# A change to a kernel

A Trainium2 kernel in Tile for eight cores. Each change is traced through the code before it is run; then its result is given, and at the end why.

## The inputs

From the reference program:

~~~python
D_MODEL = 1024
BATCH = 1
SEQ = 1024
DEPTH = 1
HEAD_DIM = 64
GRID_W = 64
NA_HEADS = 8
NA_KH_MAX = 8
NA_KW = 16
NA_QCB = NA_KW
NA_SPAN = 2 * NA_KW
SW_HEADS = 8
SW_KV_HEADS = 2
SW_WINDOW = 128
SW_BLOCK = 128
T5_BUCKETS = 32
T5_MAX_DIST = 128
FFN_HIDDEN = -(-8 * D_MODEL // (3 * 256)) * 256
A_W = NA_HEADS * HEAD_DIM
B_QW = SW_HEADS * HEAD_DIM
B_KVW = SW_KV_HEADS * HEAD_DIM
IN_WIDTHS = [A_W, A_W, A_W, B_QW, B_KVW, B_KVW, D_MODEL, D_MODEL]
IN_WIDTH = sum(IN_WIDTHS)
IN_SPLITS = list(np.cumsum(IN_WIDTHS)[:-1])
RMS_EPS = 1e-6
NEG_INF = -1e30
kernel_name = "hybrid_natten_swa_gated_encoder_block"
_drawn_inputs = setup_float32
def setup_float32(seed: int = 0) -> dict:
    key = jax.random.key(0)
    ks = jax.random.split(key, 18)
    f32 = jnp.float32
    def w(k, shape, fan_in):
        return jax.random.normal(k, shape, f32) * fan_in ** -0.5
    def gain(k, shape):
        return 1.0 + 0.05 * jax.random.normal(k, shape, f32)
    return {
        "x": jax.random.normal(ks[0], (BATCH, SEQ, D_MODEL), f32),
        "norm_mix": gain(ks[1], (DEPTH, D_MODEL)),
        "w_in": w(ks[2], (DEPTH, D_MODEL, IN_WIDTH), D_MODEL),
        "q_norm_a": gain(ks[3], (DEPTH, HEAD_DIM)),
        "k_norm_a": gain(ks[4], (DEPTH, HEAD_DIM)),
        "rpb_a": 0.1 * jax.random.normal(ks[5], (DEPTH, 2 * NA_KH_MAX - 1, 2 * NA_KW - 1, NA_HEADS), f32),
        "q_norm_b": gain(ks[6], (DEPTH, HEAD_DIM)),
        "k_norm_b": gain(ks[7], (DEPTH, HEAD_DIM)),
        "sink_b": 1.0 + 0.5 * jax.random.normal(ks[8], (DEPTH, SW_HEADS), f32),
        "t5_table": 0.1 * jax.random.normal(ks[9], (T5_BUCKETS, SW_HEADS), f32),
        "w_branch_a": w(ks[10], (DEPTH, A_W, D_MODEL), A_W),
        "w_branch_b": w(ks[11], (DEPTH, B_QW, D_MODEL), B_QW),
        "w_out": w(ks[12], (DEPTH, D_MODEL, D_MODEL), D_MODEL),
        "norm_ffn": gain(ks[13], (DEPTH, D_MODEL)),
        "w_gate": w(ks[14], (DEPTH, D_MODEL, FFN_HIDDEN), D_MODEL),
        "w_up": w(ks[15], (DEPTH, D_MODEL, FFN_HIDDEN), D_MODEL),
        "w_down": w(ks[16], (DEPTH, FFN_HIDDEN, D_MODEL), FFN_HIDDEN),
    }
def setup_float32(seed=0):
    import zlib
    import numpy as np
    out = dict(_drawn_inputs(seed))
    spreads = {}
    factors = {'norm_mix': 5.489,
     'q_norm_a': 8.0,
     'k_norm_a': 8.0,
     'rpb_a': 6.878,
     'q_norm_b': 8.0,
     'k_norm_b': 8.0,
     'sink_b': 8.0,
     't5_table': 8.0,
     'norm_ffn': 6.508}
    for name, (base, spread) in spreads.items():
        noise = np.random.default_rng([zlib.crc32(name.encode()), seed]).standard_normal(out[name].shape)
        drawn = base * np.exp(spread * noise) if base else spread * noise
        out[name] = __import__('jax').numpy.asarray(drawn.astype(out[name].dtype))
    for name, factor in factors.items():
        out[name] = (out[name] * factor).astype(out[name].dtype)
    return out
def setup_inputs():
    return {k: jnp.asarray(v).astype(jnp.bfloat16) for k, v in setup_float32(0).items()}
~~~

## The kernel

This version passes the check below.

~~~python
import numpy as np
import ml_dtypes
import concourse.bass as bass
from concourse import mybir
BF = mybir.dt.bfloat16
F16 = mybir.dt.float16
F32 = mybir.dt.float32
AF = mybir.ActivationFunctionType
ALU = mybir.AluOpType
AX = mybir.AxisListType
ALL = ("core_a", "core_b", "hbm")
GROUPS = [list(range(8))]
NEG = -1e30
EPS = 1e-6
SPAN = [0, 8, 24, 32]
TYPE = [0, 1, 1, 2]
NRING = 24
HOLD = 5
def input_shard_spec():
    return {
        "x": (None, ALL, None),
        "rpb_a": (None, None, None, ALL),
        "sink_b": (None, ALL),
        "t5_table": (None, ALL),
    }
def _t5_onehot():
    rel = np.arange(-128, 129)
    half, max_exact = 16, 8
    ret = (rel > 0).astype(np.int32) * half
    n = np.abs(rel)
    large = max_exact + (np.log(np.maximum(n, 1) / max_exact) / np.log(128 / max_exact) * (half - max_exact)).astype(np.int32)
    large = np.minimum(large, half - 1)
    bucket = ret + np.where(n < max_exact, n, large)
    oh = np.zeros((33, 512), np.float32)
    oh[32] = NEG
    for i, b in enumerate(bucket):
        oh[b, 127 + i] = 1.0
        oh[32, 127 + i] = 0.0
    return oh.astype(ml_dtypes.bfloat16)
def kernel(tc, ins, outs):
    nc = tc.nc
    ET = mybir.EngineType
    pid = nc.partition_id()
    out = outs[0][0]
    x = ins["x"][0]
    w_in = ins["w_in"][0]
    c_onehot = nc.inline_tensor(_t5_onehot(), name="c_onehot")
    c_neg = nc.inline_tensor(np.full((16, 3 * 15 * 32), NEG, np.float32).astype(ml_dtypes.bfloat16), name="c_neg")
    c_ident = nc.inline_tensor(np.eye(128, dtype=np.float16), name="c_ident")
    sel_np = np.zeros((2, 64, 4, 2, 32), np.float32)
    for j in range(4):
        for r in range(2):
            for c in range(32):
                sel_np[r, SPAN[j] + c, j, r, c] = 1.0
    cb_np = np.concatenate([np.eye(128), np.eye(128)[::-1], sel_np.reshape(128, 256)], axis=1)
    c_b = nc.inline_tensor(cb_np.astype(ml_dtypes.bfloat16), name="c_b")
    rskew = nc.dram_tensor("rskew", [3, 16, 15, 32], BF)
    tbrow = nc.dram_tensor("tbrow", [1, 512], BF)
    with tc.sbuf_pool(name="const", bufs=1) as cp, \
         tc.sbuf_pool(name="work", bufs=2) as wp, \
         tc.sbuf_pool(name="ring", bufs=1) as rp, \
         tc.psum_pool(name="ps", bufs=1) as pp, \
         tc.manual_schedule(engines={ET.PE, ET.Activation, ET.DVE, ET.Pool, ET.SP}):
        def ps(tag, shape=(128, 512), dt=F32):
            return pp.tile(list(shape), dt, tag=tag, bufs=2, name="ps_" + tag)
        def f32t():
            return wp.tile([128, 512], F32, tag="f4", bufs=4, name="f4")
        nc.scalar.preload_act_table_set("natural_log_exp_and_others")
        nc.scalar.dma_start(out=rskew.ap().rearrange("a b c d -> (a b c d)").rearrange("(p f) -> p f", p=16), in_=c_neg[:, :])
        x_own = cp.tile([128, 1024], BF, name="x_own")
        nc.sync.dma_start(out=x_own[:], in_=x)
        wv = w_in.rearrange("(k p) c -> p k c", p=128)
        kv = pid // 4
        wq = [cp.tile([128, 8, 128], BF, name=f"wq{i}") for i in range(3)]
        for i, offs in enumerate(((pid * 64, pid * 64 + 1536), (pid * 64 + 512, kv * 64 + 2048), (kv * 64 + 2176, pid * 64 + 1024))):
            if i == 2:
                rt = ins["rpb_a"][0, 0:1, 0:1, 0:1]
                def src(off, ap):
                    return bass.AP(tensor=rt.tensor, offset=rt.offset + off, ap=ap)
                def dst(off, ap):
                    return bass.AP(tensor=rskew.ap().tensor, offset=off, ap=ap)
                TS = 16 * 480
                nc.sync.dma_start(out=dst(TS, [[481, 16], [32, 15], [1, 16]]), in_=src(7, [[0, 16], [31, 15], [1, 16]]))
                nc.sync.dma_start(out=dst(8 * 480, [[481, 8], [32, 15], [1, 16]]), in_=src(7, [[0, 8], [31, 15], [1, 16]]))
                nc.sync.dma_start(out=dst(2 * TS + 8, [[481, 9], [32, 15], [1, 16]]), in_=src(7, [[0, 9], [31, 15], [1, 16]]))
                nc.sync.dma_start(out=dst(0, [[32, 15], [480, 8], [1, 16]]), in_=src(15, [[31, 15], [-1, 8], [1, 16]]))
                nc.sync.dma_start(out=dst(2 * TS + 9 * 480 + 16, [[32, 15], [480, 7], [1, 16]]), in_=src(6, [[31, 15], [-1, 7], [1, 16]]))
            for h, off in enumerate(offs):
                nc.sync.dma_start(out=wq[i][:, :, h * 64:(h + 1) * 64], in_=wv[:, :, bass.ds(off, 64)])
        ident = cp.tile([128, 128], F16, name="ident")
        nc.scalar.dma_start(out=ident[:], in_=c_ident[:, :])
        g_rows = cp.tile([16, 128], BF, name="g_rows")
        nc.scalar.dma_start(out=g_rows[0:8], in_=ins["norm_mix"][0].rearrange("(k p) -> k p", p=128))
        nc.scalar.dma_start(out=g_rows[8:16], in_=ins["norm_ffn"][0].rearrange("(k p) -> k p", p=128))
        cb = cp.tile([128, 512], BF, name="cb")
        identb, flip, sel = cb[:, 0:128], cb[:, 128:256], cb[:, 256:512].rearrange("p (j c) -> p j c", j=4)
        onehot = cp.tile([33, 512], BF, name="onehot")
        t5 = cp.tile([33, 1], BF, name="t5")
        nc.scalar.dma_start(out=onehot[:], in_=c_onehot[:, :])
        gains = cp.tile([128, 2], BF, name="gains")
        sink = cp.tile([128, 1], BF, name="sink")
        hTo = [cp.tile([128, 2, 128], F16, name=f"hTo{h}") for h in range(4)]
        hT = [cp.tile([128, 8, 2, 128], F16, tag=f"big{h}", name=f"hT{h}") for h in range(4)]
        wgi = rp.tile([128, 8, 256], BF, tag="ring", bufs=NRING, name="wgi")
        with tc.collective(replica_groups=GROUPS, shared_outs=[h[:] for h in hT], sems=4) as cc:
            nc.gpsimd.dma_start(out=t5[0:32], in_=ins["t5_table"][:, :])
            warm = cp.tile([128, 512], BF, name="warm")
            nc.vector.memset(warm[:], 0.0)
            eps1 = cp.tile([128, 1], F32, name="eps1")
            nc.vector.memset(eps1[:], EPS)
            nc.vector.memset(t5[32:33], 1.0)
            blk64 = cp.tile([128, 128], BF, name="blk64")
            nc.vector.memset(blk64[:], 0.0)
            for h in range(2):
                nc.vector.memset(blk64[h * 64:(h + 1) * 64, h * 64:(h + 1) * 64], 1.0 / 64)
            ones = cp.tile([128, 128], BF, name="ones")
            nc.vector.memset(ones[:], 1.0 / 1024)
            bias_r = cp.tile([128, 2, 3, 384], BF, tag="br", name="bias_r")
            nc.vector.memset(bias_r[:], NEG)
            def warm_up(n):
                for _ in range(n):
                    w_ps = ps("s")
                    nc.tensor.matmul(w_ps[:], lhsT=warm[:, 0:128], rhs=warm[:], start=True, stop=True)
            ss = cp.tile([128, 2], F32, name="ss")
            junk = wp.tile([128, 1024], BF, tag="junk", bufs=1, name="junk")
            nc.scalar.activation(junk[:, 0:512], x_own[:, 0:512], AF.Square, accum_out=ss[:, 0:1])
            nc.vector.tensor_tensor_reduce(out=junk[:, 512:1024], in0=x_own[:, 512:1024], in1=x_own[:, 512:1024], scale=1.0, scalar=0.0,
                                           op0=ALU.mult, op1=ALU.add, accum_out=ss[:, 1:2])
            ssb = cp.tile([128, 1], F32, name="ssb")
            nc.vector.tensor_scalar(out=ssb[:], in0=ss[:, 1:2], scalar1=1.0 / 1024, scalar2=EPS, op0=ALU.mult, op1=ALU.add)
            rx = cp.tile([128, 1], F32, name="rx")
            nc.scalar.activation(rx[:], ss[:, 0:1], AF.Ln, bias=ssb[:], scale=1.0 / 1024)
            nc.scalar.activation(rx[:], rx[:], AF.Exp, scale=-0.5)
            ho = wp.tile([128, 1024], F16, tag="x", bufs=5, name="ho")
            warm_up(8)
            gt_ps = ps("tp", (128, 16), F16)
            g16 = cp.tile([16, 128], F16, name="g16")
            nc.vector.tensor_copy(g16[:], g_rows[:])
            nc.tensor.transpose(gt_ps[:], g16[:], ident[0:16, 0:16])
            gT = cp.tile([128, 16], F16, name="gT")
            nc.vector.tensor_copy(gT[:], gt_ps[:])
            g_mix, g_ffn = gT[:, 0:8], gT[:, 8:16]
            nc.vector.tensor_scalar(out=ho[:, 0:512], in0=x_own[:, 0:512], scalar1=rx[:], scalar2=None, op0=ALU.mult)
            nc.scalar.activation(ho[:, 512:1024], x_own[:, 512:1024], AF.Copy, scale=rx[:])
            sent = []
            for h in range(4):
                if h % 2 == 0:
                    tp = ps("tp", (128, 4, 128), F16)
                    for k in range(4):
                        nc.tensor.transpose(tp[:, k], ho[:, (2 * h + k) * 128:(2 * h + k + 1) * 128], ident[:])
                nc.vector.tensor_tensor(out=hTo[h][:], in0=tp[:, 2 * (h % 2):2 * (h % 2) + 2], in1=g_mix[:, 2 * h:2 * h + 2].unsqueeze(2).to_broadcast([128, 2, 128]), op=ALU.mult)
                d = hT[h][:].rearrange("p r k t -> p r (k t)")
                inc = cc.remote_dma_broadcast_einops(d, hTo[h][:].rearrange("p k t -> p (k t)"), remote_sem=cc.sems[h], repeat="R p f -> S p R f")
                sent.append((d, inc))
            tb_ps = ps("o")
            nc.tensor.matmul(tb_ps[0:1, :], lhsT=t5[:], rhs=onehot[:], start=True, stop=True)
            tb_sb = cp.tile([1, 512], BF, name="tb_sb")
            nc.scalar.copy(tb_sb[:], tb_ps[0:1, :])
            warm_up(5)
            for h, (d, inc) in enumerate(sent):
                cc.wait_inc(cc.sems[h], inc, acquire=[d])
        nc.gpsimd.dma_start(out=tbrow[:, :], in_=tb_sb[:])
        for i, (n, p0) in enumerate((("q_norm_a", 0), ("k_norm_a", 0), ("q_norm_b", 64), ("k_norm_b", 64))):
            nc.gpsimd.dma_start(out=gains[p0:p0 + 64, i % 2:i % 2 + 1], in_=ins[n][0].rearrange("(p o) -> p o", o=1))
        nc.gpsimd.dma_start(out=sink[:], in_=ins["sink_b"][0:1, 0:1].to_broadcast([128, 1]))
        nc.gpsimd.dma_start(out=cb[:], in_=c_b[:, :])
        bias_f = cp.tile([128, 384], BF, name="bias_f")
        for r in range(16):
            if r == 8:
                nc.sync.dma_start(out=wgi[:], in_=wv[:, :, bass.ds(pid * 256 + 2304, 256)])
                nc.sync.dma_start(out=bias_f[:], in_=bass.AP(tensor=tbrow.ap().tensor, offset=0, ap=[[1, 128], [1, 384]]))
            g, rs = r // 8, min(max(r - 4, 0), 8)
            c0 = (rs - 4 * g) * 32
            p0 = (r - 8 * g) * 16
            nc.sync.dma_start(out=bias_r[p0:p0 + 16, g, :, c0:c0 + 256],
                              in_=dst((rs - r + 7) * 32, [[480, 16], [TS, 3], [1, 256]]))
        bias_b = cp.tile([128, 384], BF, name="bias_b")
        gain = cp.tile([128, 1], F32, name="gain")
        nc.vector.scalar_tensor_tensor(out=gain[:], in0=gains[:, 0:1], scalar=-0.125, in1=gains[:, 1:2], op0=ALU.mult, op1=ALU.mult)
        nsink = cp.tile([128, 1], F32, name="nsink")
        nc.vector.tensor_scalar(out=nsink[:], in0=sink[:], scalar1=-1.0, scalar2=None, op0=ALU.mult)
        sb_mid = [cp.tile([128, 385], F32, name=f"sb_mid{i}") for i in range(3)]
        sb_end = [cp.tile([128, 257], F32, name=f"sb_end{i}") for i in range(2)]
        for s in sb_mid:
            nc.vector.tensor_copy(s[:, 384:385], nsink[:])
        for s in sb_end:
            nc.vector.tensor_copy(s[:, 256:257], nsink[:])
        def ring(shape, src_ap, name, hold=False):
            t_ = rp.tile(shape, BF, tag="ring", bufs=NRING, name=name)
            if hold:
                nc.vector.memset(t_[0:1, 0:1, 0:1], 0.0)
            nc.sync.dma_start(out=t_[:], in_=src_ap)
            return t_
        wab = []
        wba_v = ins["w_branch_a"][0].rearrange("(h d) n -> d h n", d=64)
        wbb_v = ins["w_branch_b"][0].rearrange("(h d) n -> d h n", d=64)
        for i in range(4):
            t_ = rp.tile([128, 2, 1024], BF, tag="ring", bufs=NRING, name="wab")
            nc.sync.dma_start(out=t_[0:64], in_=wba_v[:, 2 * i:2 * i + 2])
            nc.sync.dma_start(out=t_[64:128], in_=wbb_v[:, 2 * i:2 * i + 2])
            wab.append(t_)
        wo_v = ins["w_out"][0].rearrange("(k p) n -> p k n", p=128)
        wo = [ring([128, 2, 1024], wo_v[:, 2 * i:2 * i + 2], "wo") for i in range(4)]
        wg_v = ins["w_gate"][0].rearrange("(k p) n -> p k n", p=128)
        wu_v = ins["w_up"][0].rearrange("(k p) n -> p k n", p=128)
        wd_v = ins["w_down"][0].rearrange("(k p) n -> p k n", p=128)
        ffn_w = []
        def load_ffn(j):
            gt = ring([128, 8, 256], wg_v[:, :, j * 256:(j + 1) * 256], "gt", j == HOLD)
            ut = ring([128, 8, 256], wu_v[:, :, j * 256:(j + 1) * 256], "ut")
            ffn_w.append((gt, ut))
        for j in range(HOLD):
            load_ffn(j)
        qT = cp.tile([128, 1024], F16, name="qT")
        kT = cp.tile([128, 1024], F16, name="kT")
        qv = qT[0:64].rearrange("p (g j r c) -> p g j r c", g=2, j=4, r=8)
        kvw = kT[0:64].rearrange("p (r c) -> p r c", c=64)
        v_a = cp.tile([128, 4, 4, 64], BF, name="v_a")
        v_t = cp.tile([128, 8, 128], BF, name="v_t")
        pjs, rss, sqs = {}, {}, {}
        def mm_qk(h, i, ks=range(8)):
            if (h, i) not in pjs:
                pjs[h, i] = ps("s" if (h, i) == (1, 0) else "pj")
            for k in ks:
                nc.tensor.matmul(pjs[h, i][:], lhsT=wq[i][:, k], rhs=hT[k // 2][:, 4 * h:4 * h + 4, k % 2], start=(k == 0), stop=(k == 7))
        def sq_qk(h, i):
            sq = wp.tile([128, 512], BF, tag="sq", bufs=3, name="sq")
            nc.scalar.activation(sq[:], pjs[h, i][:], AF.Square)
            sqs[h, i] = sq
        def ms_qk(h, i):
            ms = ps("tp")
            nc.tensor.matmul(ms[:], lhsT=blk64, rhs=sqs[h, i][:], start=True, stop=True)
            ln = f32t()
            nc.scalar.activation(ln[:], ms[:], AF.Ln, bias=eps1[:])
            rs = f32t()
            nc.scalar.activation(rs[:], ln[:], AF.Exp, scale=-0.5)
            rss[h, i] = rs
        def nm_qk(h, i):
            pj, rs = pjs[h, i], rss[h, i]
            if i:
                nc.vector.scalar_tensor_tensor(out=kT[:, h * 512:(h + 1) * 512], in0=pj[:], scalar=gain[:], in1=rs[:], op0=ALU.mult, op1=ALU.mult)
            else:
                nc.vector.tensor_tensor(out=qT[64:128, h * 512:(h + 1) * 512], in0=pj[64:128], in1=rs[64:128], op=ALU.mult)
        def nm_qa(h):
            pj, rs = pjs[h, 0], rss[h, 0]
            nc.vector.tensor_tensor(out=qv[:, h], in0=pj[0:64].rearrange("p (r j c) -> p j r c", r=8, j=4),
                                    in1=rs[0:64].rearrange("p (r j c) -> p j r c", r=8, j=4), op=ALU.mult)
        pvs = {}
        def mm_v(t):
            if t % 4 == 0:
                pvs[t // 4] = ps("o", (128, 4, 128))
            for k in range(8):
                nc.tensor.matmul(pvs[t // 4][:, t % 4], lhsT=hT[k // 2][:, t, k % 2], rhs=wq[2][:, k], start=(k == 0), stop=(k == 7))
        def ev_v(t):
            (nc.vector.tensor_copy if t < 4 else nc.scalar.copy)(v_t[:, t:t + 4], pvs[t // 4][:])
        def mm_sel(G):
            pv = ps("tp")
            for g in range(G, G + 2):
                for j in range(4):
                    for r2 in range(2):
                        c = (g - G) * 256 + j * 64
                        nc.tensor.matmul(pv[r2 * 64:(r2 + 1) * 64, c:c + 64], lhsT=sel[:, j], rhs=v_t[:, 2 * g + r2, 64:128], start=True, stop=True)
            nc.scalar.copy(v_a[:, G:G + 2], pv[:].rearrange("p (g j d) -> p g j d", g=2, j=4))
        OT = cp.tile([128, 8, 128], BF, name="OT")
        OTf = OT[:].rearrange("p s t -> p (s t)")
        blk = {}
        def st_score(kind, n):
            s_ps = ps("s")
            if kind == "a":
                g, j = n // 4, n % 4
                nk = ne = 384
                nc.tensor.matmul(s_ps[:, 0:nk], lhsT=qT[0:64, n * 128:(n + 1) * 128],
                                 rhs=kvw[:, 4 * g:4 * g + nk // 32, SPAN[j]:SPAN[j] + 32], start=True, stop=True)
                s = wp.tile([128, 384], F32, tag="s", bufs=2, name="s")
                bias, init = bias_r[:, g, TYPE[j], 0:nk], 1e30
                vs = [v_a[:, g + c, j] for c in range(3)]
            else:
                lo, hi = max(0, n - 1), min(8, n + 2)
                nk = (hi - lo) * 128
                ne = nk + 1
                b0 = (lo - n + 1) * 128
                nc.tensor.matmul(s_ps[:, 0:nk], lhsT=qT[64:128, n * 128:(n + 1) * 128], rhs=kT[64:128, lo * 128:hi * 128], start=True, stop=True)
                s = sb_end[n // 7] if n in (0, 7) else sb_mid[n % 3]
                bias, init = bias_b[:, b0:b0 + nk], nsink[:]
                vs = [v_t[:, lo + c, 0:64] for c in range(hi - lo)]
            blk[kind, n] = (s_ps, s, bias, init, nk, ne, vs)
        def st_exp(kind, n):
            s_ps, s, bias, init, nk, ne, vs = blk[kind, n]
            m = wp.tile([128, 1], F32, tag="m", bufs=4, name="m")
            nc.vector.tensor_tensor_reduce(out=s[:, 0:nk], in0=s_ps[:, 0:nk], in1=bias, scale=1.0, scalar=init,
                                           op0=ALU.add, op1=ALU.min, accum_out=m[:])
            p = wp.tile([128, 385], F16, tag="p", bufs=4, name="p")
            sm = wp.tile([128, 1], F32, tag="sm", bufs=4, name="sm")
            nc.scalar.activation(p[:, 0:ne], s[:, 0:ne], AF.Exp, bias=m[:], scale=-1.0, accum_out=sm[:])
            blk[kind, n] = [p, nk, vs, sm]
        def st_rec(kind, n):
            sm = blk[kind, n][3]
            rs = wp.tile([128, 1], F32, tag="rs", bufs=4, name="rs")
            nc.vector.reciprocal(rs[:], sm[:])
            blk[kind, n][3] = rs
        def st_norm(kind, n):
            p, nk, vs, rs = blk[kind, n]
            pn = wp.tile([128, 384], F16, tag="pn", bufs=3, name="pn")
            nc.vector.tensor_scalar(out=pn[:, 0:nk], in0=p[:, 0:nk], scalar1=rs[:], scalar2=None, op0=ALU.mult)
            blk[kind, n] = [pn, nk, vs]
        tps = {}
        def st_pt(i):
            bl = steps[i]
            tp = ps("tp", (128, 6, 128), F16)
            pT = wp.tile([128, 6, 128], F16, tag="pT", bufs=2, name="pT")
            w = 0
            for kn in bl:
                pn, nk, vs = blk[kn][:3]
                blk[kn] = (pn, nk, vs, pT, w)
                for c in range(nk // 128):
                    nc.tensor.transpose(tp[:, w + c], pn[:, c * 128:(c + 1) * 128], ident[:])
                w += nk // 128
            tps[i] = (tp, pT, w)
        def st_ev(i):
            tp, pT, w = tps[i]
            if i % 2:
                nc.scalar.copy(pT[:, 0:w], tp[:, 0:w])
            else:
                nc.vector.tensor_copy(pT[:, 0:w], tp[:, 0:w])
        o_of = {}
        def st_o(i):
            for kind, n in steps[i]:
                if n % 4 == 0:
                    o_of[kind, n // 4] = ps("o")
            todo = [(c, kn) for c in range(3) for kn in steps[i]]
            if len({kind for kind, n in steps[i]}) == 1:
                todo.sort(key=lambda u: u[1])
            for c, (kind, n) in todo:
                pn, nk, vs, pT, w = blk[kind, n]
                o = o_of[kind, n // 4][0:64] if kind == "a" else o_of[kind, n // 4][64:128]
                if c < len(vs):
                    nc.tensor.matmul(o[:, (n % 4) * 128:(n % 4 + 1) * 128], lhsT=vs[c], rhs=pT[:, w + c], start=(c == 0), stop=(c == len(vs) - 1))
        def st_ot(kind, n):
            h = n // 4
            o = o_of[kind, h][0:64] if kind == "a" else o_of[kind, h][64:128]
            if n % 2:
                n0 = n % 4 - 1
                if kind == "a":
                    nc.vector.tensor_copy(OTf[0:64, h * 512:(h + 1) * 512].rearrange("p (r j c) -> p j r c", r=8, j=4)[:, n0:n0 + 2],
                                          o.rearrange("p (j r c) -> p j r c", j=4, r=8)[:, n0:n0 + 2])
                else:
                    nc.scalar.copy(OTf[64:128, (n - 1) * 128:(n + 1) * 128], o[:, n0 * 128:(n0 + 2) * 128])
        egs = [cp.tile([128, 8, 128], F16, name=f"egs{i}") for i in range(2)]
        eg = cp.tile([128, 2, 8, 128], F16, name="eg")
        gp_of = {}
        def st_gate(q):
            u, k = q // 8, q % 8
            i, h = u // 2, u % 2
            if k == 0:
                gp_of[u] = ps("pj")
            nc.tensor.matmul(gp_of[u][:], lhsT=wgi[:, k, i * 128:(i + 1) * 128], rhs=hT[k // 2][:, 4 * h:4 * h + 4, k % 2], start=(k == 0), stop=(k == 7))
        def st_tanh(u):
            i, h = u // 2, u % 2
            nc.scalar.activation(egs[i][:, 4 * h:4 * h + 4], gp_of[u][:].rearrange("p (s t) -> p s t", s=4), AF.Tanh, scale=0.5)
        def send_gate(cc, i):
            return cc.remote_dma_broadcast_einops(eg[:, i], egs[i][:], remote_sem=cc.sems[i], rearrange="R p S t -> S p R t")
        for p in range(4):
            for h, i in ((0, 0), (0, 1), (1, 0)):
                mm_qk(h, i, (2 * p, 2 * p + 1))
        steps = [[("b", 0)], [("b", 1)], [("b", 2)]] + [[("a", i), ("b", i + 3)] for i in range(5)] + [[("a", 5), ("a", 6)], [("a", 7)]]
        gq = [0]
        def gates(n):
            for _ in range(n):
                if gq[0] < 32:
                    st_gate(gq[0])
                    gq[0] += 1
                    if gq[0] % 8 == 0 and gq[0] > 8:
                        st_tanh(gq[0] // 8 - 1)
        def negate(g):
            nc.vector.tensor_scalar(out=bias_r[:, g], in0=bias_r[:, g], scalar1=-1.0, scalar2=None, op0=ALU.mult)
        def scores(n):
            for kn in steps[n] if n < len(steps) else []:
                st_score(*kn)
        def normalize(n):
            for st in (st_rec, st_norm):
                for kn in steps[n] if 0 <= n < len(steps) else []:
                    st(*kn)
        orecv = wp.tile([128, 8, 128], BF, tag="x", bufs=5, name="orecv")
        with tc.collective(replica_groups=GROUPS, shared_outs=[eg[:, 0], eg[:, 1], orecv[:]], sems=3) as cc:
            negate(0)
            sq_qk(0, 0)
            sq_qk(0, 1)
            ms_qk(0, 0)
            mm_v(0)
            ms_qk(0, 1)
            for t in range(1, 4):
                mm_v(t)
            nm_qk(0, 0)
            nm_qa(0)
            ev_v(0)
            nm_qk(0, 1)
            sq_qk(1, 0)
            mm_v(4)
            mm_v(5)
            bb_ps = ps("tp")
            nc.tensor.matmul(bb_ps[:, 0:384], lhsT=flip, rhs=bias_f[:], start=True, stop=True)
            nc.vector.tensor_scalar(out=bias_b[:], in0=bb_ps[:, 0:384], scalar1=-1.0, scalar2=None, op0=ALU.mult)
            mm_qk(1, 1, range(4))
            ms_qk(1, 0)
            scores(0)
            mm_qk(1, 1, range(4, 8))
            sq_qk(1, 1)
            st_exp(*steps[0][0])
            nm_qk(1, 0)
            nm_qa(1)
            mm_v(6)
            mm_v(7)
            ms_qk(1, 1)
            scores(1)
            st_exp(*steps[1][0])
            gates(8)
            normalize(0)
            nm_qk(1, 1)
            scores(2)
            st_exp(*steps[2][0])
            st_pt(0)
            ev_v(4)
            normalize(1)
            negate(1)
            mm_sel(0)
            st_ev(0)
            mm_sel(2)
            st_tanh(0)
            st_pt(1)
            scores(3)
            incs = {}
            for n in range(3, 12):
                for kn in steps[n] if n < len(steps) else []:
                    st_exp(*kn)
                normalize(n - 1)
                if n - 2 < len(steps):
                    st_ev(n - 2)
                scores(n + 1)
                gates(2)
                if n - 3 < len(steps):
                    st_o(n - 3)
                gates(2)
                if n - 1 < len(steps):
                    st_pt(n - 1)
                if 0 <= n - 3 < len(steps):
                    for kn in steps[n - 3]:
                        st_ot(*kn)
                for i in range(2):
                    if gq[0] >= 16 * (i + 1) and i not in incs:
                        incs[i] = send_gate(cc, i)
            st_o(9)
            st_ot(*steps[9][0])
            incs[2] = cc.remote_dma_broadcast_einops(orecv[:], OT[:], remote_sem=cc.sems[2], rearrange="R p S t -> S p R t")
            for i, d in enumerate((eg[:, 0], eg[:, 1], orecv[:])):
                cc.wait_inc(cc.sems[i], incs[i], acquire=[d])
        warm_up(5)
        nc.scalar.preload_act_table_set("natural_log_exp_and_others")
        for j in range(HOLD, 11):
            load_ffn(j)
        dn_w = []
        for hf in range(2):
            for i in range(0, 22, 4):
                n = min(4, 22 - i)
                dn_w.append(ring([128, n, 512], wd_v[:, i:i + n, hf * 512:(hf + 1) * 512], "dn"))
        yT = wp.tile([128, 8, 128], BF, tag="x", bufs=5, name="yT")
        f = lambda a: a.rearrange("p i t -> p (i t)")
        for hf in range(2):
            pa_ = ps("s", (128, 4, 128))
            pb_ = ps("pj", (128, 4, 128))
            for i in range(4):
                c = hf * 4 + (0, 2, 1, 3)[i]
                for r in range(8):
                    nc.tensor.matmul(pa_[:, i], lhsT=wab[r // 2][0:64, r % 2, c * 128:(c + 1) * 128], rhs=orecv[0:64, r], start=(r == 0), stop=(r == 7))
                    nc.tensor.matmul(pb_[:, i], lhsT=wab[r // 2][64:128, r % 2, c * 128:(c + 1) * 128], rhs=orecv[64:128, r], start=(r == 0), stop=(r == 7))
            ya, yb = f32t(), f32t()
            nc.vector.scalar_tensor_tensor(out=ya[:].rearrange("p (i t) -> p i t", i=2), in0=eg[:, :, 2 * hf:2 * hf + 2].rearrange("p i r t -> p i (r t)"), scalar=1.0, in1=pa_[:].rearrange("p (i r) t -> p i (r t)", i=2), op0=ALU.add, op1=ALU.mult)
            nc.vector.scalar_tensor_tensor(out=yb[:].rearrange("p (i t) -> p i t", i=2), in0=eg[:, :, 4 + 2 * hf:6 + 2 * hf].rearrange("p i r t -> p i (r t)"), scalar=1.0, in1=pb_[:].rearrange("p (i r) t -> p i (r t)", i=2), op0=ALU.add, op1=ALU.mult)
            nc.vector.tensor_tensor(out=f(yT[:, hf * 4:hf * 4 + 4]), in0=ya[:], in1=yb[:], op=ALU.add)
        x2 = cp.tile([128, 1024], F32, tag="br", name="x2")
        x2b = wp.tile([128, 1024], BF, tag="x", bufs=5, name="x2b")
        h2T = wp.tile([128, 8, 128], BF, tag="x", bufs=5, name="h2T")
        sqT = wp.tile([128, 8, 128], BF, tag="x", bufs=5, name="sqT")
        po = [ps("o") for _ in range(2)]
        for ks in (range(4), range(4, 8)):
            for hf in range(2):
                for k in ks:
                    nc.tensor.matmul(po[hf][:], lhsT=yT[:, k - k % 4 + (0, 2, 1, 3)[k % 4]], rhs=wo[k // 2][:, k % 2, hf * 512:(hf + 1) * 512], start=(k == 0), stop=(k == 7))
        def resid(o, hf):
            nc.vector.scalar_tensor_tensor(out=o[:, hf * 512:(hf + 1) * 512], in0=po[hf][:], scalar=0.5, in1=x_own[:, hf * 512:(hf + 1) * 512], op0=ALU.mult, op1=ALU.add)
        resid(x2b, 0)
        resid(x2b, 1)
        for hf in range(2):
            tp = ps("tp", (128, 4, 128), BF)
            for k in range(4):
                nc.tensor.transpose(tp[:, k], x2b[:, hf * 512 + k * 128:hf * 512 + (k + 1) * 128], identb)
            nc.vector.tensor_tensor(out=h2T[:, hf * 4:hf * 4 + 4], in0=tp[:], in1=g_ffn[:, hf * 4:hf * 4 + 4].unsqueeze(2).to_broadcast([128, 4, 128]), op=ALU.mult)
            nc.scalar.activation(sqT[:, hf * 4:hf * 4 + 4], tp[:], AF.Square)
        resid(x2, 0)
        resid(x2, 1)
        rB = cp.tile([128, 128], F32, name="rB")
        def row_scale():
            ms = ps("tp")
            for k in range(8):
                nc.tensor.matmul(ms[:, 0:128], lhsT=ones, rhs=sqT[:, k], start=(k == 0), stop=(k == 7))
            lnB = cp.tile([128, 128], F32, name="lnB")
            nc.scalar.activation(lnB[:], ms[:, 0:128], AF.Ln, bias=eps1[:])
            nc.scalar.activation(rB[:], lnB[:], AF.Exp, scale=-0.5)
            nc.scalar.preload_act_table(AF.Silu)
        us = cp.tile([128, 22, 128], BF, name="us")
        for j in range(11):
            pg = ps("pj" if j % 2 else "s", (128, 4, 128))
            for wi, wt in enumerate(ffn_w[j]):
                for i in range(2):
                    for k in range(8):
                        nc.tensor.matmul(pg[:, wi * 2 + i], lhsT=wt[:, k, i * 128:(i + 1) * 128], rhs=h2T[:, k], start=(k == 0), stop=(k == 7))
            if j == 0:
                row_scale()
            gu = f32t()
            g4 = gu[:].rearrange("p (i t) -> p i t", i=4)
            nc.vector.tensor_tensor(out=g4, in0=pg[:], in1=rB[:].unsqueeze(1).to_broadcast([128, 4, 128]), op=ALU.mult)
            sl = wp.tile([128, 2, 128], F32, tag="sl", bufs=2, name="sl")
            nc.scalar.activation(sl[:], g4[:, 0:2], AF.Silu)
            nc.vector.tensor_tensor(out=us[:, 2 * j:2 * j + 2], in0=g4[:, 2:4], in1=sl[:], op=ALU.mult)
        every = [cp.tile([128, 8, 256], BF, tag=f"big{i}", name="every") for i in range(4)]
        ov = out.rearrange("(r p) f -> p r f", p=128)
        with tc.collective(replica_groups=GROUPS, shared_outs=[e[:] for e in every], sems=4) as cc:
            incs = []
            for i in range(4):
                acc = ps("o" if i < 2 else "tp")
                w0, hf = i % 2 * 256, i // 2
                for k in range(22):
                    nc.tensor.matmul(acc[:, 0:256], lhsT=us[:, k], rhs=dn_w[hf * 6 + k // 4][:, k % 4, w0:w0 + 256], start=(k == 0), stop=(k == 21))
                res = cp.tile([128, 256], BF, name=f"res{i}")
                nc.vector.tensor_tensor(out=res[:], in0=acc[:, 0:256], in1=x2[:, i * 256:(i + 1) * 256], op=ALU.add)
                incs.append(cc.remote_dma_broadcast_einops(every[i][:], res[:], remote_sem=cc.sems[i], repeat="R p f -> S p R f"))
            for i in range(4):
                cc.wait_inc(cc.sems[i], incs[i], acquire=[every[i][:]])
        for i in range(4):
            nc.scalar.dma_start(out=ov[:, :, i * 256:(i + 1) * 256], in_=every[i][:])
~~~

## The check

Each version is built for the chip and then run in the instruction-level simulator with its race detector on. The run must end, and the outputs must be finite and agree with the reference within bounds. A version can fail by a data race, a semaphore race, a deadlock, NaN or inf, wrong values, a read of memory that it has not written, or a refusal by the build. The simulator fills memory that was never written with NaN and refuses most reads of bytes that still belong to an earlier tile. Tile gives a tile its slot at its first write; tiles of one tag take their slots in the order in which the code first writes them, while other ready work may be reordered; a deadlock over slots is found when the kernel is built.

## Change 1, to the kernel above

~~~diff
--- before.py
+++ after.py
@@ -15,7 +15,7 @@
 SPAN = [0, 8, 24, 32]
 TYPE = [0, 1, 1, 2]
 NRING = 24
-HOLD = 5
+HOLD = 7
 def input_shard_spec():
     return {
         "x": (None, ALL, None),
@@ -66,13 +66,15 @@
         def f32t():
             return wp.tile([128, 512], F32, tag="f4", bufs=4, name="f4")
         nc.scalar.preload_act_table_set("natural_log_exp_and_others")
-        nc.scalar.dma_start(out=rskew.ap().rearrange("a b c d -> (a b c d)").rearrange("(p f) -> p f", p=16), in_=c_neg[:, :])
+        nc.gpsimd.dma_start(out=rskew.ap().rearrange("a b c d -> (a b c d)").rearrange("(p f) -> p f", p=16), in_=c_neg[:, :])
         x_own = cp.tile([128, 1024], BF, name="x_own")
         nc.sync.dma_start(out=x_own[:], in_=x)
         wv = w_in.rearrange("(k p) c -> p k c", p=128)
         kv = pid // 4
         wq = [cp.tile([128, 8, 128], BF, name=f"wq{i}") for i in range(3)]
         for i, offs in enumerate(((pid * 64, pid * 64 + 1536), (pid * 64 + 512, kv * 64 + 2048), (kv * 64 + 2176, pid * 64 + 1024))):
+            for h, off in enumerate(offs):
+                nc.sync.dma_start(out=wq[i][:, :, h * 64:(h + 1) * 64], in_=wv[:, :, bass.ds(off, 64)])
             if i == 2:
                 rt = ins["rpb_a"][0, 0:1, 0:1, 0:1]
                 def src(off, ap):
@@ -85,18 +87,15 @@
                 nc.sync.dma_start(out=dst(2 * TS + 8, [[481, 9], [32, 15], [1, 16]]), in_=src(7, [[0, 9], [31, 15], [1, 16]]))
                 nc.sync.dma_start(out=dst(0, [[32, 15], [480, 8], [1, 16]]), in_=src(15, [[31, 15], [-1, 8], [1, 16]]))
                 nc.sync.dma_start(out=dst(2 * TS + 9 * 480 + 16, [[32, 15], [480, 7], [1, 16]]), in_=src(6, [[31, 15], [-1, 7], [1, 16]]))
-            for h, off in enumerate(offs):
-                nc.sync.dma_start(out=wq[i][:, :, h * 64:(h + 1) * 64], in_=wv[:, :, bass.ds(off, 64)])
+        g_rows = cp.tile([16, 128], BF, name="g_rows")
+        nc.scalar.dma_start(out=g_rows[0:8], in_=ins["norm_mix"][0].rearrange("(k p) -> k p", p=128))
         ident = cp.tile([128, 128], F16, name="ident")
         nc.scalar.dma_start(out=ident[:], in_=c_ident[:, :])
-        g_rows = cp.tile([16, 128], BF, name="g_rows")
-        nc.scalar.dma_start(out=g_rows[0:8], in_=ins["norm_mix"][0].rearrange("(k p) -> k p", p=128))
         nc.scalar.dma_start(out=g_rows[8:16], in_=ins["norm_ffn"][0].rearrange("(k p) -> k p", p=128))
         cb = cp.tile([128, 512], BF, name="cb")
         identb, flip, sel = cb[:, 0:128], cb[:, 128:256], cb[:, 256:512].rearrange("p (j c) -> p j c", j=4)
         onehot = cp.tile([33, 512], BF, name="onehot")
         t5 = cp.tile([33, 1], BF, name="t5")
-        nc.scalar.dma_start(out=onehot[:], in_=c_onehot[:, :])
         gains = cp.tile([128, 2], BF, name="gains")
         sink = cp.tile([128, 1], BF, name="sink")
         hTo = [cp.tile([128, 2, 128], F16, name=f"hTo{h}") for h in range(4)]
@@ -104,6 +103,9 @@
         wgi = rp.tile([128, 8, 256], BF, tag="ring", bufs=NRING, name="wgi")
         with tc.collective(replica_groups=GROUPS, shared_outs=[h[:] for h in hT], sems=4) as cc:
             nc.gpsimd.dma_start(out=t5[0:32], in_=ins["t5_table"][:, :])
+            nc.gpsimd.dma_start(out=onehot[:], in_=c_onehot[:, :])
+            bias_r = cp.tile([128, 2, 3, 384], BF, tag="br", name="bias_r")
+            nc.gpsimd.memset(bias_r[:], NEG)
             warm = cp.tile([128, 512], BF, name="warm")
             nc.vector.memset(warm[:], 0.0)
             eps1 = cp.tile([128, 1], F32, name="eps1")
@@ -115,8 +117,6 @@
                 nc.vector.memset(blk64[h * 64:(h + 1) * 64, h * 64:(h + 1) * 64], 1.0 / 64)
             ones = cp.tile([128, 128], BF, name="ones")
             nc.vector.memset(ones[:], 1.0 / 1024)
-            bias_r = cp.tile([128, 2, 3, 384], BF, tag="br", name="bias_r")
-            nc.vector.memset(bias_r[:], NEG)
             def warm_up(n):
                 for _ in range(n):
                     w_ps = ps("s")
@@ -132,7 +132,7 @@
             nc.scalar.activation(rx[:], ss[:, 0:1], AF.Ln, bias=ssb[:], scale=1.0 / 1024)
             nc.scalar.activation(rx[:], rx[:], AF.Exp, scale=-0.5)
             ho = wp.tile([128, 1024], F16, tag="x", bufs=5, name="ho")
-            warm_up(8)
+            warm_up(9)
             gt_ps = ps("tp", (128, 16), F16)
             g16 = cp.tile([16, 128], F16, name="g16")
             nc.vector.tensor_copy(g16[:], g_rows[:])
@@ -145,10 +145,10 @@
             sent = []
             for h in range(4):
                 if h % 2 == 0:
-                    tp = ps("tp", (128, 4, 128), F16)
+                    tps = [ps("tp" if h else "pj", (128, 2, 128), F16) for _ in range(2)]
                     for k in range(4):
-                        nc.tensor.transpose(tp[:, k], ho[:, (2 * h + k) * 128:(2 * h + k + 1) * 128], ident[:])
-                nc.vector.tensor_tensor(out=hTo[h][:], in0=tp[:, 2 * (h % 2):2 * (h % 2) + 2], in1=g_mix[:, 2 * h:2 * h + 2].unsqueeze(2).to_broadcast([128, 2, 128]), op=ALU.mult)
+                        nc.tensor.transpose(tps[k // 2][:, k % 2], ho[:, (2 * h + k) * 128:(2 * h + k + 1) * 128], ident[:])
+                nc.vector.tensor_tensor(out=hTo[h][:], in0=tps[h % 2][:], in1=g_mix[:, 2 * h:2 * h + 2].unsqueeze(2).to_broadcast([128, 2, 128]), op=ALU.mult)
                 d = hT[h][:].rearrange("p r k t -> p r (k t)")
                 inc = cc.remote_dma_broadcast_einops(d, hTo[h][:].rearrange("p k t -> p (k t)"), remote_sem=cc.sems[h], repeat="R p f -> S p R f")
                 sent.append((d, inc))
@@ -166,14 +166,13 @@
         nc.gpsimd.dma_start(out=cb[:], in_=c_b[:, :])
         bias_f = cp.tile([128, 384], BF, name="bias_f")
         for r in range(16):
-            if r == 8:
-                nc.sync.dma_start(out=wgi[:], in_=wv[:, :, bass.ds(pid * 256 + 2304, 256)])
-                nc.sync.dma_start(out=bias_f[:], in_=bass.AP(tensor=tbrow.ap().tensor, offset=0, ap=[[1, 128], [1, 384]]))
             g, rs = r // 8, min(max(r - 4, 0), 8)
             c0 = (rs - 4 * g) * 32
             p0 = (r - 8 * g) * 16
             nc.sync.dma_start(out=bias_r[p0:p0 + 16, g, :, c0:c0 + 256],
                               in_=dst((rs - r + 7) * 32, [[480, 16], [TS, 3], [1, 256]]))
+        nc.sync.dma_start(out=bias_f[:], in_=bass.AP(tensor=tbrow.ap().tensor, offset=0, ap=[[1, 128], [1, 384]]))
+        nc.sync.dma_start(out=wgi[:], in_=wv[:, :, bass.ds(pid * 256 + 2304, 256)])
         bias_b = cp.tile([128, 384], BF, name="bias_b")
         gain = cp.tile([128, 1], F32, name="gain")
         nc.vector.scalar_tensor_tensor(out=gain[:], in0=gains[:, 0:1], scalar=-0.125, in1=gains[:, 1:2], op0=ALU.mult, op1=ALU.mult)
~~~

### Trace

1. Hunks in order.
 - `HOLD` goes from 5 to 7: the number of gate/up pairs loaded early into tag "ring".
 - The `c_neg` fill of DRAM `rskew` moves from the scalar queue to the gpsimd queue.
 - The `wq[2]` loads move ahead of the five `rpb_a` copies into `rskew`.
 - `g_rows[0:8]` is loaded before `ident`.
 - The `onehot` load moves from scalar to gpsimd, inside the first collective.
 - The `bias_r` memset moves from vector to gpsimd and earlier.
 - `warm_up(8)` becomes `warm_up(9)`, tag "s".
 - One "tp" tile [128,4,128] F16 per pair of `h` becomes two [128,2,128] tiles, tag "pj" at h=0 and "tp" at h=2.
 - The `wgi` and `bias_f` loads move from r == 8 to after the `bias_r` loop, and their order is swapped.

2. HOLD: do 24 ring slots still suffice before anything is released? First writes in code order are `wgi` (1), `wab` (2–5), `wo` (6–9), then `load_ffn(0..6)`, 14 tiles (10–23). That is 23 of 24, so no early load waits on a slot. With HOLD = 5 the count was 19.
 The `wgi` tile() call stands far above, but its first write is the DMA after the `r` loop, still before the first `wab` write, so the order is unchanged.

3. The held loads follow. `load_ffn(7)` passes `j == HOLD`, so `gt7` is tile 24, takes the free slot, and gets `nc.vector.memset(t_[0:1, 0:1, 0:1], 0.0)` after the second collective. Its DMA then overwrites that element, a write after a write on a tile that Tile orders.
 `ut7` is tile 25 and needs the slot of `wgi`. Its last reader is gate matmul 31. `gates(8)` plus 9 trips of `gates(2)` twice asks for 8 + 36 = 44, capped at 32, so all the readers are issued before this point.
 Tiles 26–29 (`gt8` to `ut9`) take the `wab` slots, freed by the branch matmuls. Tiles 30–33 (`gt10`, `ut10` and two `dn`) take the `wo` slots, freed by the `po` matmuls. Tiles 34–43 (ten `dn`) take the slots of pairs 0 to 4, freed at j = 0..4.
 Could this close a cycle? PE needs `gt8` only at j = 8, after the branch matmuls. `gt10` waits on the `po` matmuls, which of the ring tiles read only `wo`, loaded long before. The dn tiles wait on FFN trips 0–4, whose weights are all early loads. Each wait points backwards in PE order, and the SP queue carries nothing else that PE needs in between. No deadlock. `ffn_w` is appended in order 0..10, so indices hold, and no ring slot changes size.

4. `c_neg` on gpsimd: is `rskew` filled before it is patched? The fill writes all of `rskew` as 16 rows of 1440 elements. The five sync copies then write parts of it, and 16 sync reads follow. The two queues were already different ones, so order always came from tracked accesses to the same DRAM tensor. The fill is still first in program order, so each sync copy depends on it.
 Operand legality: DRAM to DRAM, BF to BF, no transpose, which gpsimd may issue.

5. The `wq` loop: `src`, `dst` and `TS` are still defined in trip i = 2, `dst` and `TS` before their use in the `bias_r` loop. Each trip loads its two halves, columns 0–63 and 64–127, with the same `offs`. `wq[2]` is complete, and only SP issue order moved. The `h` of that loop is not read afterwards.

6. `g_rows`, `ident`, `onehot`. `g16` copies all 16 rows, and both DMAs write them above it. `ident` is written before the first transpose. `onehot` rows 0–32 are written by the gpsimd DMA, in code before the `tb_ps` matmul, the only reader. The new gpsimd load touches neither the shared outputs `hT` nor `cc.sems`. It adds one DMA ahead of the broadcasts without waiting on any of them.

7. `bias_r` on gpsimd: can Pool write it, and who comes after? It is an SBUF bf16 tile of 2·3·384 elements, 4608 bytes a partition, and memset is among GpSimd's operations with no PSUM involved. The next accesses are the 16 sync DMAs into windows of it, then `negate`, which reads every element; windows not covered by DMA hold NEG from the memset.
 The Trainium skill warns that consecutive Pool instructions do not bar the eight cores from one another. Here the consumers are DMAs and VectorE, so they wait on the memset's completion through Tile's semaphores. The nearby Pool work (`t5`, `onehot` and the remote sends) touches other bytes.
 VectorE contention over the shared port stalls but does not corrupt. `x2` takes tag "br" later, after the score readers of `bias_r`, as that tag demands.

8. The transpose split at h=0: two "pj" tiles, slots 0 and 1. k=0,1 write `tps[0][:,0..1]` from chunks 0 and 1; k=2,3 write `tps[1]` from chunks 2 and 3. `hTo[0]` reads `tps[0]` with gains columns 0:2. At h=1 no new tiles are made, and `tps[1]` goes with columns 2:4.
 At h=2, `(2*h+k)` gives 4..7; tiles are "tp", `hTo[2]` takes chunks 4,5 and `hTo[3]` takes 6,7. Shapes are [128,2,128] on both inputs and the output, so values equal the former ones.

9. Are there enough banks? Four tags times two buffers is eight banks, each tile padded to one, so the smaller F16 tile adds none. "tp" order: `gt_ps` takes one buffer, the first h=2 tile the other, and the second h=2 tile waits for `gt_ps`, released by the copy into `gT`. That copy stands earlier on VectorE and depends only on the earlier transpose, so PE is not stuck.
 "pj" next serves `pjs[0,0]` and `pjs[0,1]`, after `tps[0]` and `tps[1]` were read into `hTo[0]` and `hTo[1]`; those reads depend on nothing later.
 Bank conflict: VectorE reading `tps[0]` while PE writes `tps[1]` is now two different banks.
 Written bits: each 2-byte transpose has unit step and an even run of 128, so every element lands at its own address. Later matmuls in these banks begin with `start` true.

10. Does the name `tps` clash with the dictionary? `tps = {}` is executed after the first collective and before `st_pt` or `st_ev` runs, so those closures see the dictionary. No later line reads the old list, nor the former prologue `tp`.

11. The ninth warm matmul rotates "s" once more, and every `w_ps` is unread. `pjs[1,0]` takes whichever buffer is next. Harmless.

12. `bias_f` and `wgi` after the loop. `bias_f` reads `tbrow`, written by gpsimd above it in code, and feeds `bb_ps` later. The fill of `tbrow` does not wait on SP, so SP blocking there cannot cycle. `wgi` is written before the first gate matmul, and `wab` loads still come after it.

13. Weighing: the riskiest new accesses are the Pool memset of `bias_r` beneath the sync DMAs, and the "pj" pair reused by `pjs`. The first closes on Tile's tracking of the tile named in `nc.gpsimd.memset(bias_r[:], NEG)` and the `bias_r[p0:p0 + 16, ...]` writes. The second closes on the `tps` reads into `hTo` standing ahead of `mm_qk`. Ring use of 23 out of 24 fits. The forecast is a pass, with the remaining doubt in the unprinted internals of the collective around the added Pool work.

Verdict before the run: it passes the check (chance of passing: 88 in 100).

### Result

The version passed the check.

## Why change 1 passed

A near version produced NaN or inf:

~~~text
concourse.bass_interp.WorkerFailure: Worker process crashed during simulation: 1 (exit code 1), 2 (exit code 1), 3 (exit code 1), 4 (exit code 1), 5 (exit code 1), 6 (exit code 1), 7 (exit code 1), 8 (exit code 1)
Worker 1 raised bass_rust.NonfiniteError: rs_624 has 128 nonfinite elements, 100%
(The other workers' errors are in this exception's `raised`, and on stderr.)
~~~

From that version to this one:

~~~diff
--- before.py
+++ after.py
@@ -67,4 +67,5 @@
             return wp.tile([128, 512], F32, tag="f4", bufs=4, name="f4")
         nc.scalar.preload_act_table_set("natural_log_exp_and_others")
+        nc.gpsimd.dma_start(out=rskew.ap().rearrange("a b c d -> (a b c d)").rearrange("(p f) -> p f", p=16), in_=c_neg[:, :])
         x_own = cp.tile([128, 1024], BF, name="x_own")
         nc.sync.dma_start(out=x_own[:], in_=x)
@@ -102,5 +103,4 @@
         wgi = rp.tile([128, 8, 256], BF, tag="ring", bufs=NRING, name="wgi")
         with tc.collective(replica_groups=GROUPS, shared_outs=[h[:] for h in hT], sems=4) as cc:
-            nc.gpsimd.dma_start(out=rskew.ap().rearrange("a b c d -> (a b c d)").rearrange("(p f) -> p f", p=16), in_=c_neg[:, :])
             nc.gpsimd.dma_start(out=t5[0:32], in_=ins["t5_table"][:, :])
             nc.gpsimd.dma_start(out=onehot[:], in_=c_onehot[:, :])
~~~

The place most easily broken is the order of writes to `rskew`. The `c_neg` fill writes all 3·16·15·32 = 23040 elements of it; the five sync copies from `rpb_a` must land afterwards, and the 16 `bias_r` loads then read it. Change 1 puts the fill on gpsimd but keeps it above those copies. Tile orders overlapping writes to a tensor as the code writes them, so the copies win whichever queue carries each.

In the near version the fill stood inside the first collective, below the five copies. The same tracking then ordered it after them, and it erased the table.

The message fits, reckoned by hand. Every loaded bias becomes bf16(-1e30), whose magnitude is about 1.00026e30. After `negate`, every `s` of an "a" block is that value, above the fp32 start `init` of 1e30, so `m` stays 1e30. The exponent `m - s` is near -2.6e26, every exponential is 0, `sm` is 0 and `nc.vector.reciprocal(rs[:], sm[:])` gives inf in all rows. `rs_624` with 128 nonfinite elements fits a [128,1] tile, and the only tile that the code names "rs" is the one in `st_rec`; by this reckoning it belongs to an "a" block, though the message does not name the block. "b" blocks keep their sink column.

The deciding rule, later writes win in code order, comes from the code and Tile's dependency tracking.

The trace in hindsight. Step 4 decided it: "The fill is still first in program order, so each sync copy depends on it". The near version's failure confirms that this order carries the result, though step 13 ranked the Pool memset and the "pj" pair as riskier. Recounted: 23 of 24 early ring tiles, 43 in all, 44 gate requests capped at 32, 1440 elements a row, 4608 bytes for `bias_r`. Step 12 says too much in "does not wait on SP": in the code's PE order the `tb_ps` matmul stands after the transposes of `ho`, which need the SP load of `x_own`. That load stands first on SP, so the conclusion that nothing cycles holds. Step 13 left its doubt on the collective's unprinted internals around the added Pool work; the pass settles that for the simulator only, and a chip run is not run.

To carry over. When a fill that covers a whole DRAM tensor is moved to another queue or place, check that it still stands in the code above every partial write that patches the tensor, since Tile orders overlapping writes as written and a late fill erases the patches without any race.
